# A change to a kernel

A Trainium2 kernel in raw Bass. Each change is traced through the code before it is run; then its result is given, and at the end why.

## The inputs

From the reference program:

~~~python
D_MODEL = 1024
BATCH = 1
SEQ = 256
DEPTH = 2
GRID_W = 64
CTX_LEN = 256
N_EVEN = (DEPTH + 1) // 2
N_ODD = DEPTH // 2
HEAD_DIM = 64
ATTN_HEADS = 8
KV_HEADS = 2
GQA_GROUP = ATTN_HEADS // KV_HEADS
WINDOW = 128
ATTN_BLOCK = 128
ROPE_BASE = 10000.0
GMLP_GROUPS = 8
GMLP_DIM = 64
CHUNK = 128
Q_W = ATTN_HEADS * HEAD_DIM
KV_W = KV_HEADS * HEAD_DIM
A_W = GMLP_GROUPS * GMLP_DIM
IN_W = Q_W + 2 * KV_W + 2 * A_W
MIX_W = Q_W + A_W
POOL_WINDOWS = (2, 4, 8, 16)
POOL_GROUPS = 4
POOL_DIM = D_MODEL // POOL_GROUPS
PEER_HEADS = 8
PEER_NKEYS = 128
PEER_EXPERTS = PEER_NKEYS * PEER_NKEYS
PEER_TOPK = 16
PEER_DKEY = 256
PEER_DHALF = PEER_DKEY // 2
PEER_BLOCK = 128
N_MOD = 6
EPS = 1e-6
DEPTH_2 = 1
NSA_HEADS = 8
NSA_KV_GROUPS = 2
NSA_HEADS_PER_GROUP = NSA_HEADS // NSA_KV_GROUPS
NSA_HEAD_DIM = 64
CMP_BLOCK = 32
CMP_STRIDE = 16
CMP_RATIO = CMP_BLOCK // CMP_STRIDE
CMP_HIDDEN = 256
SLC_BLOCK = 64
SLC_TOPK = 16
WINDOW_2 = 512
Q_BLOCK = 128
GLA_HEADS = 4
GLA_KEY_DIM = 64
def setup_inputs(seed=0):
    out = dict(first_inputs(seed))
    for name, value in second_inputs(seed + 1).items():
        if name != "x":
            out[name + "_2"] = value
    return out
def setup_inputs(seed=0):
    import zlib
    import numpy as np
    out = dict(_drawn_inputs(seed))
    spreads = {}
    factors = {'attn_sink': 8.0,
     'gmlp_b_s': 3.473,
     'pool_scale': 3.291,
     'cmp_pos_k_2': 64.0,
     'cmp_b1_k_2': 64.0,
     'cmp_b2_k_2': 64.0,
     'cmp_pos_v_2': 31.231,
     'cmp_b1_v_2': 28.04,
     'cmp_b2_v_2': 28.212,
     'gla_norm_g_2': 7.335,
     'b_grp_2': 28.96,
     'b_exp_2': 14.339,
     'g_final_2': 8.439,
     'cmp_w1_k_2': 3.696,
     'cmp_w2_k_2': 3.507,
     'g_ffn_2': 4.641}
    for name, (base, spread) in spreads.items():
        noise = np.random.default_rng([zlib.crc32(name.encode()), seed]).standard_normal(out[name].shape)
        drawn = base * np.exp(spread * noise) if base else spread * noise
        out[name] = __import__('jax').numpy.asarray(drawn.astype(out[name].dtype))
    for name, factor in factors.items():
        out[name] = (out[name] * factor).astype(out[name].dtype)
    return out
~~~

## The kernel

This version passes the check below. Parts that the changes do not touch are left out, as marked.

~~~python
from contextlib import ExitStack
import concourse.bass as bass
import numpy as np
from concourse import mybir
F32 = mybir.dt.float32
U32 = mybir.dt.uint32
I32 = mybir.dt.int32
ALU = mybir.AluOpType
ACT = mybir.ActivationFunctionType
AX = mybir.AxisListType.X
P = 128
T = 256
NT = T // P
D = 1024
KT = D // P
# ... lines 16 to 18 left out
RING = 4
# ... lines 20 to 22 left out
HEAD = 16
# ... lines 24 to 37 left out
COL_AT, COL_W = offsets([
    ("c", 8), ("cctx", 8), ("b_a", 2), ("bs", 8), ("posk", 16), ("posv", 16), ("wsT", 1024), ("keysT", 512),
    ("w2k", 128), ("w2v", 128), ("wr", 288), ("wa2", 256)])
ROW_AT, ROW_W = offsets([
# ... lines 42 to 48 left out
FIRST = (0, 2, 1, 3)
# ... lines 50 to 63 left out
    return sum(NT if name in TILED else 1 for name in earlier) + (t if tag in TILED else 0) + 1
def query_no(l, s):
    return 9 * l + s + 2
def normed(tag, n):
    return NT * NORMS.index(tag) + n
def turned(tag, n):
    return 4 * TURNS.index(tag) + n
# ... lines 71 to 85 stand in the diff
    return GROUPS * l + (n - GSLOTS) // PER + 1
# ... lines 87 to 89 left out
def shape_constants():
# ... lines 91 to 108 left out
    row, col = (t // 64).astype(np.float32), (t % 64).astype(np.float32)
# ... lines 110 to 138 left out
def program(nc, a, out):
    ctx = ExitStack()
    with ctx:
# ... lines 142 to 147 left out
        S = Sems()
        const = sb("const", [P, CONST_W])
        cols = sb("cols", [P, COL_W])
        rows = sb("rows", [P, ROW_W])
# ... lines 152 to 155 left out
        hT = sb("hT", [P, KT, T])
# ... lines 157 to 159 left out
        arena = sb("arena", [P, ARENA])
        bank = [ctx.enter_context(nc.psum_tensor(f"bank{i}", [P, 512], F32)) for i in range(8)]
# ... lines 162 to 186 left out
        ones = cst("ones")
        band = cst("band").rearrange("p (k g t) -> p k g t", k=NT, g=4)
        wsT = col("wsT").rearrange("p (g q) -> p g q", g=8)
        keysT = col("keysT").rearrange("p (l s n) -> p l s n", l=2, s=2)
        wr = col("wr").rearrange("p (k n) -> p k n", k=KT)
        cv = Carve(0)
# ... lines 193 to 200 stand in the diff
        qk = m1(NT, 640)
# ... lines 202 to 210 left out
        tmp1 = m1(NT * 320)
# ... lines 212 to 222 stand in the diff
        G_arena = pe_(4, 2 * D)
# ... lines 224 to 228 left out
        qb = pe_(4, 4, P)
        gx = qb.rearrange("p a b c -> p (a b c)")[:, 0:D].rearrange("p (a b) -> p a b", a=2)
        s16 = [pe_(16, P), gvec[:, :, :].rearrange("p a b -> p (a b)").rearrange("p (a b) -> p a b", b=P)]
# ... lines 232 to 251 left out
        def dealt(name, c, k=KT):
            chunks = DEALT[name]
            at = k * sum(n for _, n in chunks[:c])
            return a[name][:, at:at + k * chunks[c][1]].rearrange("p (k n) -> p k n", k=k)
        loads, slots, freed, wat = [], [], [], {}
        turn = list(range(RING))
        def enter(load, used, k=None):
            turn.append(turn.pop(0 if k is None else turn.index(k)))
            slots.append(turn[-1])
            loads.append(load)
            freed.append(used)
        def stream(tag, aps, used, places=None):
            wat[tag] = len(loads)
            for c, ap in enumerate(aps):
                enter(ap, used(c), places and places[c])
        lent = {}
        def lend(l):
# ... lines 269 to 271 left out
            for k in lent[l]:
                turn.remove(k)
        def regain(l, at):
            turn[at:at] = lent[l]
# ... lines 276 to 294 stand in the diff
        stream("w1k", [dealt("cmp_w1_k_2", 0, 16)], lambda c: ("hid", 1))
        stream("w1v", [dealt("cmp_w1_v_2", 0, 16)], lambda c: ("hid", 2))
        stream("in2_fill", [dealt("w_in_2", c) for c in Z_ORDER[3:8]], lambda i: ("pin2", 2 * i + 8))
        stream("nsa", [dealt("w_proj_nsa_2", 0, 4)], lambda c: ("branch", 4))
        stream("in2_last", [dealt("w_in_2", c) for c in Z_ORDER[8:10]], lambda i: ("pin2", 2 * i + 18))
# ... lines 300 to 309 stand in the diff
                if i >= first:
                    return wat[tag] + i - first
        def slot(i):
            _, k, n = loads[i].shape
            return ring[:, slots[i], 0:k * n].rearrange("p (k n) -> p k n", k=k)
        w_landed = [S[f"w_landed{i}"] for i in range(RING)]
        def wait_weight(eng, i):
            eng.wait_ge(w_landed[slots[i]], 16 * sum(loads[j] is not None and slots[j] == slots[i] for j in range(i + 1)))
# ... lines 318 to 402 left out
        def flat(ap):
            return ap.rearrange("p a b -> p (a b)")
        block = ctx.enter_context(nc.Block())
        @block.sync
        def _(sp):
# ... lines 408 to 417 stand in the diff
                sp.dma_start(gvec[:, i % 2, :], a["gains"][i:i + 1, :].to_broadcast([P, D])).then_inc(g_landed[i % 2], 16)
            def load_weight(i):
                earlier = [j for j in range(i) if slots[j] == slots[i]]
                if earlier:
                    sem, value = freed[earlier[-1]]
                    sp.wait_ge(S[sem], value)
                sp.dma_start(slot(i), loads[i]).then_inc(w_landed[slots[i]], 16)
            def load_weights(tag, n):
                for i in range(wat[tag], wat[tag] + n):
                    load_weight(i)
# ... lines 428 to 436 left out
            sp.dma_start(ctxn, a["ctx"].rearrange("(t p) d -> p t d", p=P)).then_inc(S["in_ctx"], 16)
            load_weight(wat["in1"])
            load_weight(wat["in1"] + 1)
# ... lines 440 to 484 stand in the diff
            load_weights("in2_fill", 5)
            load_weights("nsa", 1)
# ... lines 487 to 491 left out
            sp.wait_ge(S["x_mix"], NT * 3)
# ... lines 493 to 504 left out
        def _(pool):
            for l in range(2):
                for n in range(PICKS * NT):
# ... lines 508 to 512 left out
                    elif n % (2 * HEAD) == 0:
                        pool.wait_ge(S["idx_ready"], 9 * l + n // (2 * HEAD) + 2)
# ... lines 515 to 522 stand in the diff
                        out=gslot(l, n), out_offset=None, in_=a["experts"],
# ... lines 524 to 526 left out
        def _(act_):
# ... lines 528 to 549 left out
            def transposes_out(tag, dst=hT):
                for g in range(4):
# ... lines 552 to 565 stand in the diff
            root_table()
            def first_out(i):
                act_.wait_ge(S["modp"], i + 1)
                act_.activation(mparts[:, i], bank[i % 2][:, :], ACT.Copy).then_inc(S["modp_ev"], 1)
                act_.wait_ge(S["mod"], i + 1)
                c = FIRST[i]
                act_.activation(flat(mod)[:, 512 * c:512 * c + 512], bank[2 + i % 2][:, :], ACT.Copy).then_inc(S["mod_ev"], 1)
# ... lines 573 to 643 left out
            def peer(l):
                tag = f"t2_{l}"
                def enter(t):
                    act_.wait_ge(S["x_mix"], NT * l + t + 1)
                    tile_sum(x, h, t)
                    tile_root(f"n2_{l}", t)
                def turned_out(g):
                    act_.wait_ge(S["turned"], turned(tag, g + 1))
                    act_.activation(hT[:, 4 * (g % 2):4 * (g % 2) + 4, P * (g // 2):P * (g // 2) + P],
                                    bank[g][:, :].rearrange("p (k t) -> p k t", k=4), ACT.Copy).then_inc(S["turned_ev"], 1)
                def query_out(s):
                    act_.wait_ge(S["pq"], query_no(l, s))
                    act_.activation(flat(qb[:, s % 4]), bank[4 + s % 2][:, :], ACT.Copy).then_inc(S["pq_ev"], 1)
                def head_out(hh):
                    act_.wait_ge(S["pq"], 9 * l + hh + 1)
# ... lines 659 to 668 stand in the diff
                def gate_out(m, head=1):
# ... lines 670 to 672 left out
                    act_.activation(part, part, ACT.Exp).then_inc(S["gate_exp"], 1)
# ... lines 674 to 687 stand in the diff
                    act_.wait_ge(S["down_used"], GROUPS * l + j + 1)
# ... lines 689 to 699 left out
                for j in range(GROUPS):
# ... lines 701 to 704 left out
                    if j - 3 in QUERIED:
                        score_out(QUERIED[j - 3])
                    if j == 4:
# ... lines 708 to 718 stand in the diff
                    if l == 0 and (g, i) == (13, 0):
# ... lines 720 to 878 left out
        def _(v):
            link = Chain(v, S["dve_chain"])
            def bc(ap, axis, n):
                ap = ap.unsqueeze(axis)
                shape = list(ap.shape)
                shape[axis] = n
                return ap.to_broadcast(shape)
# ... lines 886 to 906 left out
            def add_tile(t, banks, gain, tag, done):
                for c in range(2):
                    v.wait_ge(S[tag], 2 * t + c + 1)
                    part = x[:, t, 512 * c:512 * c + 512]
                    link(v.tensor_tensor(gt[:, c], bank[banks[c]][:, :], gain[:, 512 * c:512 * c + 512], ALU.mult))
                    ins = v.tensor_tensor(part, part, gt[:, c], ALU.add)
                    if c:
                        ins.then_inc(S[done], 1)
                    else:
                        link(ins)
# ... lines 917 to 951 left out
                v.tensor_copy(both[:, :, k:k + 1], cols[:, 8 * k:8 * k + 8].rearrange("p (a b) -> p a b", b=1)).then_inc(S["cB"], 1)
            v.tensor_copy(cwin[:, :, 31:32], cols[:, 0:8].rearrange("p (a b) -> p a b", b=1)).then_inc(S["cB"], 1)
# ... lines 954 to 960 left out
            for half in range(2):
                v.wait_ge(S["mod_ev"], 2 * half + 2)
                scale = by_half(mod[:, 1], half)
# ... lines 964 to 1064 left out
            def out1(it):
# ... lines 1066 to 1072 left out
                v.tensor_tensor(heads[:, 2 * (it % 2):2 * (it % 2) + 2],
                                bank[6][:, 256 * (it % 2):256 * (it % 2) + 256].rearrange("p (a j d) -> p a j d", a=2, j=2),
                                bc(by_pair_out(ast[:, 5]), 3, 64), ALU.mult).then_inc(S["attn_o"], 1)
            softmax1(0)
            softmax1(1)
# ... lines 1078 to 1091 stand in the diff
            gain_into(mod[:, 4], "norm2_0").then_inc(S["gain_used"], 1)
            v.wait_ge(S["gain_used"], 2)
            def peer(l):
                def start(t):
                    v.wait_ge(S["x_mix"], NT * l + t + 1)
                    tile_mean(f"n2_{l}", t)
# ... lines 1098 to 1111 stand in the diff
                        for hh in range(h0, h1):
                            ins = v.tensor_tensor(cand[:, hh].rearrange("p (a b) -> p a b", a=16),
# ... lines 1114 to 1148 left out
                def down(g):
                    t, hh = g // 8, g % 8
                    for k in range(HEAD):
                        row = gslot(l, HEAD * g + k)[:, 0:D]
# ... lines 1153 to 1171 left out
                            gates(g // 2 + 1)
                def add_experts(t):
                    v.wait_ge(S["up_used"], GROUPS * l + GROUPS // NT * (t + 1))
                    v.wait_ge(S["pq_ev"], query_no(l, 7))
                    for c in range(2):
                        link(v.tensor_tensor(gx[:, c], bank[2 * t + c][:, :], mod[:, 5, 512 * c:512 * c + 512], ALU.mult))
# ... lines 1178 to 1188 stand in the diff
                        tile_mean("n1_1", 0)
                    if l == 0 and g == 14:
                        v.wait_ge(S["mod_ev"], 16 + 6)
                        gain_into(mod[:, 1], "norm1_1").then_inc(S["gain_used"], 1)
                        pool_scale = wait_gain(v, "pool")
                        v.tensor_tensor(mod[:, 2], mod[:, 2], pool_scale, ALU.mult).then_inc(S["gain_used"], 1)
# ... lines 1195 to 1215 left out
            norm("nmix", x, h, g)
# ... lines 1217 to 1223 stand in the diff
                link(v.tensor_scalar(ang[:, i], cst("inv"), posf[:, i:i + 1], None, ALU.mult))
# ... lines 1225 to 1271 left out
            for t in range(NT):
                link(rope2(qr[:, t, 0:512], z[:, t, Z_Q:Z_Q + 512], rtmp[:, 0:256], 4, t))
# ... lines 1274 to 1279 stand in the diff
            b2k = rows[0:64, ROW_AT["b2k"][0]:ROW_AT["b2k"][0] + 64]
            b2v = rows[0:64, ROW_AT["b2v"][0]:ROW_AT["b2v"][0] + 64]
# ... lines 1282 to 1387 left out
            for i, n in enumerate(HALVES):
                b_first, b_later = halves(flat_b, n)
                first, later = halves(decays[i], n)
# ... lines 1391 to 1405 left out
            for i, n in enumerate(HALVES):
                v.wait_ge(S["lev_exp"], i + 1)
                first, later = halves(decays[i], n)
# ... lines 1409 to 1572 left out
        def _(pe):
            def bc(ap, axis, n):
                ap = ap.unsqueeze(axis)
                shape = list(ap.shape)
                shape[axis] = n
                return ap.to_broadcast(shape)
            def accumulate(dst, pairs):
                for i, (lhsT, rhs) in enumerate(pairs):
                    ins = pe.matmul(dst, lhsT, rhs, start=i == 0, stop=i == len(pairs) - 1)
                return ins
            def tile(ap, t):
                return ap[:, P * t:P * t + P]
# ... lines 1585 to 1587 left out
            def transposes(tag, src, ready, per=1):
                for g in range(4):
# ... lines 1590 to 1594 left out
                    for q in range(4):
# ... lines 1596 to 1609 stand in the diff
                    c, t = k // 2, k % 2
                    if k % 2 == 0:
                        wait_weight(pe, first + c)
# ... lines 1613 to 1615 left out
                    accumulate(bank[4 + k % 4][:, 0:widths[c]], [(tile(hT[:, i], t), w[:, i]) for i in range(KT)]).then_inc(
                        S[tag], 1)
            def quartered(dst, column, w):
                for k in range(2):
                    for j in range(4):
# ... lines 1621 to 1639 stand in the diff
                wait_weight(pe, wat["mod0"] + i)
                if i >= 2:
                    pe.wait_ge(S["modp_ev"], i - 1)
                quartered(bank[i % 2], lambda q: both[:, q], slot(wat["mod0"] + i)).then_inc(S["modp"], 1)
            def first_total(i):
                pe.wait_ge(S["modp_ev"], i + 1)
                if i >= 2:
                    pe.wait_ge(S["mod_ev"], i - 1)
                row = 32 * FIRST[i]
# ... lines 1649 to 1651 left out
            def context_total(i):
# ... lines 1653 to 1656 left out
                row = 32 * FIRST[i]
# ... lines 1658 to 1666 left out
            def in_tiles(*tiles):
                for k in tiles:
                    i, n = wat["in1"] + k // 2, INC[k // 2][1]
                    if k % 2 == 0:
                        wait_weight(pe, i)
                    if k == 3:
                        pe.wait_ge(S["pin1_ev"], 1)
                    elif k == 4:
                        pe.wait_ge(S["a_s_ev"], 4)
                    elif k > 4:
                        pe.wait_ge(S["pin1_ev"], k)
                    accumulate(bank[IN_BANK[k]][:, 0:n], [(tile(hT[:, q], k % 2), slot(i)[:, q]) for q in range(KT)]).then_inc(
# ... lines 1679 to 1690 stand in the diff
            first_part(0)
            pe.wait_ge(S["in_modb"], 64)
# ... lines 1693 to 1701 left out
            pe.wait_ge(S["turned_ev"], turned("t1_0", 4))
            in_tiles(0)
# ... lines 1704 to 1709 stand in the diff
            pe.wait_ge(S["rope1"], 2)
# ... lines 1711 to 1715 left out
            pe.wait_ge(S["turned_ev"], turned("tctx", 4))
# ... lines 1717 to 1724 stand in the diff
                pe.transpose(tile(bank[2], t), qk[:, t, 512:640], ident)
# ... lines 1726 to 1753 left out
            def value1(k):
# ... lines 1755 to 1762 left out
                accumulate(bank[6][:, at:at + 64], [(pT[:, k % 2, b], vals[b]) for b in range(4)]).then_inc(S["a_pv"], 1)
# ... lines 1764 to 1770 stand in the diff
                turn1(4 * it)
                if it < 3:
                    scores1(it + 1, 3)
                for p in range(4):
# ... lines 1775 to 1790 stand in the diff
                gmlp_mix(t)
            pe.wait_ge(S["rows_made"], 1)
            pe.wait_ge(S["a_s_ev"], 16)
            pe.wait_ge(S["pin1_ev"], 8)
            for r in range(8):
                if r >= 4:
                    pe.wait_ge(S["mod_ev"], 8 + r - 3)
                pe.matmul(bank[r % 4][:, :], rows_of(r), mrows, start=True, stop=True).then_inc(S["mod"], 1)
            pe.wait_ge(S["mod_ev"], 16)
# ... lines 1800 to 1806 stand in the diff
                    ins = pe.matmul(bank[4 + k // 2][:, 256 * (k % 2):256 * (k % 2) + 256], tile(h[:, t], k), band[:, t, k // 2],
                                    start=t == 0 and k % 2 == 0, stop=t == NT - 1, skip_group_check=True)
                    if t == NT - 1:
                        ins.then_inc(S["operands"], 1)
            def peer(l):
                tag, ready = f"t2_{l}", f"n2_{l}"
                def turn(t):
                    pe.wait_ge(S["normed"], normed(ready, t + 1))
                    for half in range(2):
                        g = 2 * t + half
                        for q in range(4):
# ... lines 1818 to 1836 stand in the diff
                        ins = pe.matmul(tile(bank[6 + s % 2], k), qb[:, s % 4, k], keysT[:, l, k % 2], start=True, stop=True)
                    ins.then_inc(S["ps"], 1)
                def first_query(hh):
                    i = wat[f"wq{l}"]
                    if hh == 0:
                        wait_weight(pe, i)
                        pe.wait_ge(S["turned_ev"], turned(tag, 2))
                    for k in range(2):
                        ins = accumulate(tile(bank[4 + hh], k),
# ... lines 1846 to 1869 stand in the diff
                    if l == 0 and (g, i) == (BLOCKS - 1, 0):
                        pe.wait_ge(S["mod_ev"], 16 + 10)
# ... lines 1872 to 1874 left out
                    for k in range(PER):
                        row = gslot(l, PER * j + k)[:, D:2 * D]
# ... lines 1877 to 1883 left out
                    if j in QUARTERS:
                        quarter(*QUARTERS[j])
                    if (g, i) == (SHADOW, 7):
# ... lines 1887 to 1899 stand in the diff
            pool_bands(1)
            wait_weight(pe, wat["pool"])
# ... lines 1902 to 2101 left out
            for t in range(NT):
                pe.wait_ge(S["AT"], 2 + 2 * len(HALVES))
                for q in range(2):
                    for c in (2 * t, 2 * t + 1):
                        if c:
                            pe.matmul(bank[t][:, 256 * q:256 * q + 256], QZ[:, q, c], st[:, c, q], start=c in (1, 2), stop=False,
                                      skip_group_check=True)
# ... lines 2109 to 2137 left out
            with pe.If(crowded == 0):
# ... lines 2139 to 2153 left out
                def combine(i):
                    pe.wait_ge(S["ysb_made"], 2 * (i + 1))
                    pe.wait_ge(S["selT_made"], i + 1)
                    for t in range(NT):
                        for c in range(2):
                            ins = pe.matmul(bank[4 + 2 * t + c][:, :], selT[:, t], ysb[:, c], start=i == 0, stop=i == PAIRS - 1,
                                            skip_group_check=True)
# ... lines 2161 to 2213 left out
_ROWS = {"sink": "attn_sink", "glag": "gla_norm_g_2", "b1k": "cmp_b1_k_2", "b1v": "cmp_b1_v_2", "b2k": "cmp_b2_k_2",
# ... lines 2215 to 2235 left out
    cols = np.concatenate([part[n] for n in COL_AT], 1)
    row = {n: f[_ROWS[n]].reshape(-1) for n in _ROWS}
    row["brt"] = np.concatenate([f["b_grp_2"][0], f["b_exp_2"][0]])
    rows = np.concatenate([row[n] for n in ROW_AT])[None]
# ... lines 2240 to 2266 left out
~~~

## The check

Each version is built for the chip and then run in the instruction-level simulator with its race detector on. The run must end, and the outputs must be finite and agree with the reference within bounds. A version can fail by a data race, a semaphore race, a deadlock, NaN or inf, wrong values, a read of memory that it has not written, or a refusal by the build. The simulator fills memory that was never written with NaN and refuses most reads of bytes that still belong to an earlier tile. The race detector takes semaphore waits and drains, with what follows from them, as order. Queue order serves between TensorE's matmuls and transposes, except in the row-tile case below; on another engine it does not order a compute instruction's write after an earlier compute instruction's read, whatever the distance. It also counts as data races, when nothing orders them, two engines on one PSUM bank and 32-partition quadrant, reads included; two matmuls from different row tiles of one tiling mode into one bank and quadrant; and two Pool instructions in which different Q7 cores both read or both write the same 16 partitions, the cores being counted from each operand's start partition. A wait on an engine's compute instruction covers its earlier compute instructions. Most reads of SBUF or PSUM bytes last written under another tensor's name are refused, padding included.

## Change 1, to the kernel above

~~~diff
--- before.py
+++ after.py
@@ -71,15 +71,14 @@
 OPERANDS = {"tq1": 2, "pctx": 2, "tk1": 1, "ppool": 8, "tkc": 2, "th1": 1, "tq2": 4, "tnsa": 2, "tgla": 3, "tkd": 2, "tgo": 2}
 SHADOW = 4
 STEPS = 15
-HIDDEN = [range(10), range(10, 12)]
-EARLY = 3
-QUARTERS = {3 * (i // 2) + i % 2: (2 + (EARLY + i) // 4, (EARLY + i) % 4) for i in range(24 - EARLY)}
+ROWS = 16
+LATE = [{SHADOW: 8, SHADOW + 1: 9}, {SHADOW: 10, SHADOW + 1: 11}]
+TOTALS = [{SHADOW + 1 + c: c for c in range(10)}, {9: 10, 10: 11}]
+QUERY = [(0, 0), (1, 0), (0, 1), (1, 1), (2, 0), (3, 0), (2, 1), (3, 1)]
+QUARTERS = {3 * (i // 2) + i % 2: (3 + i // 4, i % 4) for i in range(20)}
 QUERIED = {j: s for j, (s, k) in QUARTERS.items() if k == 3}
 def selections(l, m, head=1):
     return 9 * l + (m + 1 if m else head) + 1
-def hidden(l, g):
-    c = HIDDEN[l].start + g - SHADOW
-    return [c] if c in HIDDEN[l] else []
 PER = 2
 GROUPS = PICKS * NT // PER
 def slot_free(l, n):
@@ -193,8 +192,7 @@
         mod = cv(6, D)
         m1 = Carve(cv.at)
         hflat = hT.rearrange("p a b -> p (a b)")
-        cB = hflat[:, 0:256].rearrange("p (a b) -> p a b", a=KT)
-        mpart = hflat[:, 512:1536].rearrange("p (a b) -> p a b", a=2)
+        cwin2 = hflat[:, 0:504].rearrange("p (k n) -> p k n", k=KT)
         proj = m1(NT, 1792)
         mixcat = m1(NT, D)
         mparts = mixcat.rearrange("p a (b n) -> p (a b) n", b=2)
@@ -212,11 +210,11 @@
         gst = m1(5, NT * 8)
         asts = [m1(6, 4) for _ in range(2)]
         modb = arena[:, ARENA - 512:ARENA]
-        modb1 = hflat[:, 1536:2048]
         assert m1.at <= ARENA - 512
         own = cst("band")
         cwin = own[:, 0:504].rearrange("p (k n) -> p k n", k=KT)
         mbias, mrows = own[:, 512:1024], own[:, 1024:1536]
+        mrows1, mrows2 = rows[:, 8:520], rows[:, 556:1068]
         both = own[:, 1536:1792].rearrange("p (k n) -> p k n", k=KT)
         pat = cst("pat")
         pe_ = Carve(cv.at)
@@ -276,19 +274,25 @@
         stream("mod0", [dealt("mod_w_0", c) for c in FIRST], lambda i: ("modp", i + 1))
         stream("in1", [dealt("attn_in_w", c) for c in range(4)],
                lambda c: (("pin1", 2), ("operands", operand("pctx", 2)), ("pin1", 6), ("pin1", 8))[c])
-        stream("mod0_rest", [dealt("mod_w_0", c) for c in range(4, 12)], lambda i: ("modp", 4 + i + 1), (0, 1, 0, 1, 0, 2, 1, 3))
-        stream("out1", [dealt("attn_out_w", c) for c in range(2)], lambda c: ("pout1", 3 + c), (0, 2))
-        stream("wq0", [dealt("peer_w_q_0", c) for c in range(3)], lambda c: ("pq", query_no(0, 2 * c + 1)), (1, 3, 0))
+        def mod_row(r):
+            return dealt("mod_w_0", 4 + r) if r < 8 else dealt("mod_w_1", r - 8)
+        def query_used(l):
+            return lambda c: ("pq", query_no(l, QUERY.index((c, 1))))
+        stream("rows", [mod_row(r) for r in range(15)], lambda r: ("modp", 4 + r + 1), (0, 0, 1, 0, 1, 0, 2, 1, 0, 2, 1, 0, 3, 2, 1))
+        stream("out1", [dealt("attn_out_w", c) for c in range(2)], lambda c: ("pout1", 3 + c), (0, 3))
+        stream("wq0", [dealt("peer_w_q_0", 0)], query_used(0), (2,))
+        stream("row_last", [mod_row(15)], lambda r: ("modp", 4 + 15 + 1), (1,))
+        stream("wq0_more", [dealt("peer_w_q_0", c) for c in (1, 2)], lambda i: query_used(0)(i + 1), (1, 0))
+        turn[:] = [3, 2, 1, 0]
         lend(0)
-        stream("wq0_last", [dealt("peer_w_q_0", c) for c in range(3, 4)], lambda c: ("pq", query_no(0, 7)))
-        stream("mod1", [dealt("mod_w_1", c) for c in range(10)], lambda c: ("modp", 12 + c + 1))
-        regain(0, 2)
+        stream("wq0_last", [dealt("peer_w_q_0", 3)], lambda c: query_used(0)(3))
+        stream("late0", [mod_row(8 + c) for c in (8, 9)], lambda i: ("modp", 12 + 8 + i + 1))
+        regain(0, 0)
         stream("pool", [dealt("pool_w", 0)], lambda c: ("py_pool", 4))
-        stream("wq1", [dealt("peer_w_q_1", c) for c in range(3)], lambda c: ("pq", query_no(1, 2 * c + 1)))
+        stream("wq1", [dealt("peer_w_q_1", c) for c in range(3)], query_used(1))
         lend(1)
-        stream("wq1_last", [dealt("peer_w_q_1", c) for c in range(3, 4)], lambda c: ("pq", query_no(1, 7)))
-        stream("mod1_rest", [dealt("mod_w_1", c) for c in range(10, 12)],
-               lambda c: ("modp", 12 + 10 + c + 1))
+        stream("wq1_last", [dealt("peer_w_q_1", 3)], lambda c: query_used(1)(3))
+        stream("late1", [mod_row(8 + c) for c in (10, 11)], lambda i: ("modp", 12 + 10 + i + 1))
         stream("in2", [dealt("w_in_2", c) for c in Z_ORDER[0:2]], lambda i: ("pin2", 2 * i + 2))
         regain(1, 0)
         stream("in2_third", [dealt("w_in_2", c) for c in Z_ORDER[2:3]], lambda i: ("pin2", 2 * i + 6))
@@ -300,10 +304,11 @@
         stream("gla", [dealt("w_proj_gla_2", 0, 4)], lambda c: ("branch", 8))
         stream("out2", [dealt("w_out_2", c) for c in range(2)], lambda c: ("pout2", 2 * c + 2))
         def query_load(l, c):
-            return wat[f"wq{l}"] + c if c < 3 else wat[f"wq{l}_last"]
-        def mod_load(c):
-            first = ("mod1", 0) if c < 10 else ("mod1_rest", 10)
-            return wat[first[0]] + c - first[1]
+            if c == 3:
+                return wat[f"wq{l}_last"]
+            return wat["wq0_more"] + c - 1 if l == 0 and c else wat[f"wq{l}"] + c
+        def row_load(r):
+            return wat["rows"] + r if r < 15 else wat["row_last"]
         def z_load(c):
             i = Z_ORDER.index(c)
             for tag, first in (("in2_last", 8), ("in2_fill", 3), ("in2_third", 2), ("in2", 0)):
@@ -408,10 +413,6 @@
             def load_mod_bias():
                 for c in range(4):
                     sp.dma_start(modb[32 * c:32 * c + 1], a["mod_b"][0:1, 512 * c:512 * c + 512]).then_inc(S["in_modb"], 16)
-            def load_mod1_bias(g):
-                for j in range(4):
-                    c = 4 * g + j
-                    sp.dma_start(modb1[32 * j:32 * j + 1], a["mod_b"][1:2, 512 * c:512 * c + 512]).then_inc(S["in_modb"], 16)
             def load_gain(i):
                 if i >= 2:
                     sp.wait_ge(S["gain_used"], i - 1)
@@ -440,45 +441,38 @@
             band_at = CONST_AT["band"][0]
             sp.dma_start(const[:, 288:band_at], a["const"][:, 288:band_at]).then_inc(S["in_const"], 16)
             sp.wait_ge(S["cB"], 1)
-            sp.dma_start(mbias[0:8], a["mod_b"][0, 2048:6144].rearrange("(r n) -> r n", r=8)).then_inc(S["in_pos"], 16)
+            sp.dma_start(mbias[0:8], a["mod_b"][0, 2048:6144].rearrange("(r n) -> r n", r=8)).then_inc(S["in_mbias"], 16)
+            sp.dma_start(mbias[8:20], a["mod_b"][1, :].rearrange("(r n) -> r n", r=12)).then_inc(S["in_mbias"], 16)
             load_weight(wat["in1"] + 2)
             load_weight(wat["in1"] + 3)
             sp.dma_start(cols[:, 16:COL_W], a["cols"][:, 16:COL_W]).then_inc(S["in_cols"], 16)
-            sp.dma_start(rows[:, :], a["rows"].to_broadcast([P, ROW_W])).then_inc(S["in_rows"], 16)
+            sp.dma_start(rows[:, 0:8], a["rows"][:, 0:8].to_broadcast([P, 8])).then_inc(S["in_rows"], 16)
             sp.dma_start(posi[:, :], a["pos3"]).then_inc(S["in_pos"], 16)
             load_gain(1)
-            load_weights("mod0_rest", 8)
+            load_weights("rows", 15)
             load_weights("out1", 2)
-            load_weights("wq0", 2)
-            sp.wait_ge(S["mod"], 16)
+            load_weights("wq0", 1)
+            load_weights("row_last", 1)
+            load_weights("wq0_more", 2)
+            sp.wait_ge(S["rows_made"], 2)
             sp.dma_start(const[:, band_at:CONST_W], a["const"][:, band_at:CONST_W]).then_inc(S["in_const"], 16)
-            load_weight(wat["wq0"] + 2)
             load_weights("wq0_last", 1)
-            sp.wait_ge(S["pq"], query_no(0, 7))
-            load_mod1_bias(0)
-            load_weights("mod1", 6)
-            sp.wait_ge(S["mod"], 16 + 4)
-            load_mod1_bias(1)
-            for c in range(6, 10):
-                load_weight(mod_load(c))
+            load_weights("late0", 2)
             sp.wait_ge(S["idx_ready"], 9)
             load_gain(2)
             load_gain(3)
-            sp.wait_ge(S["mod"], 16 + 8)
-            load_mod1_bias(2)
             load_gain(4)
             sp.wait_ge(S["up_used"], GROUPS)
             load_weights("pool", 1)
             load_weights("wq1", 3)
             load_weights("wq1_last", 1)
-            sp.wait_ge(S["pq"], query_no(1, 7))
-            load_mod1_bias(2)
-            load_weights("mod1_rest", 2)
+            load_weights("late1", 2)
             sp.wait_ge(S["idx_ready"], 18)
             load_gain(5)
             load_gain(6)
             sp.wait_ge(S["up_used"], 2 * GROUPS)
             load_weights("in2", 2)
+            sp.dma_start(rows[:, 8:ROW_W], a["rows"][:, 8:ROW_W].to_broadcast([P, ROW_W - 8])).then_inc(S["in_rows"], 16)
             load_weights("in2_third", 1)
             load_weights("w1k", 1)
             load_weights("w1v", 1)
@@ -515,8 +509,10 @@
                     if n >= GSLOTS:
                         if n % PER == 0:
                             pool.wait_ge(S["up_used"], slot_free(l, n))
+                    elif n == 4 and l == 0:
+                        pool.wait_ge(S["pout1"], 4)
                     elif n == 6:
-                        pool.wait_ge(S["pq"], query_no(l, 1))
+                        pool.wait_ge(S["pq"], query_no(l, QUERY.index((0, 1))))
                     elif l and n == 0:
                         pool.wait_ge(S["up_used"], GROUPS * l)
                     pool.indirect_dma_start(
@@ -552,14 +548,9 @@
                     act_.wait_ge(S["turned"], turned(tag, g + 1))
                     act_.activation(dst[:, 4 * (g % 2):4 * (g % 2) + 4, P * (g // 2):P * (g // 2) + P],
                                     bank[g][:, :].rearrange("p (k t) -> p k t", k=4), ACT.Copy).then_inc(S["turned_ev"], 1)
-            def mod_part_out(n):
-                act_.wait_ge(S["modp"], 12 + n + 1)
-                if n >= 2:
-                    act_.wait_ge(S["mod"], 16 + n - 1)
-                act_.activation(mpart[:, n % 2], bank[4 + n % 2][:, :], ACT.Copy, scale=1.0 / 32).then_inc(S["modp_ev"], 1)
             def mod_total_out(n):
                 act_.wait_ge(S["mod"], 16 + n + 1)
-                act_.activation(flat(mod)[:, 512 * n:512 * n + 512], bank[6 + n % 2][:, :], ACT.Copy).then_inc(S["mod_ev"], 1)
+                act_.activation(flat(mod)[:, 512 * n:512 * n + 512], bank[6][:, :], ACT.Copy).then_inc(S["mod_ev"], 1)
             act_.wait_ge(S["in_c"], 16)
             act_.activation(cols[:, 0:16], cols[:, 0:16], ACT.Silu).then_inc(S["silu_c"], 1)
             act_.wait_ge(S["in_ident"], 16)
@@ -659,10 +650,11 @@
                     act_.activation(flat(qb[:, 0])[:, 256 * hh:256 * hh + 256], bank[4 + hh][:, 0:256], ACT.Copy).then_inc(
                         S["pq_ev"], 1)
                     act_.wait_ge(S["ps"], 9 * l + hh + 1)
-                    act_.activation(s16[0][:, 2 * hh:2 * hh + 2, :], bank[6 + hh][:, 0:256].rearrange("p (a b) -> p a b", a=2),
+                    act_.activation(s16[0][:, 2 * hh:2 * hh + 2, :],
+                                    bank[6][:, 256 * hh:256 * hh + 256].rearrange("p (a b) -> p a b", a=2),
                                     ACT.Copy).then_inc(S["ps_ev"], 1)
                 def score_out(s):
-                    c, t = s // 2, s % 2
+                    c, t = QUERY[s]
                     act_.wait_ge(S["ps"], query_no(l, s))
                     act_.activation(s16[t][:, 4 * c:4 * c + 4, :], bank[6 + s % 2][:, :].rearrange("p (a b) -> p a b", a=4),
                                     ACT.Copy).then_inc(S["ps_ev"], 1)
@@ -674,14 +666,19 @@
                 enter(0)
                 turned_out(0)
                 turned_out(1)
-                enter(1)
+                if l:
+                    enter(1)
                 head_out(0)
                 head_out(1)
-                turned_out(2)
-                turned_out(3)
                 gate_out(0, 0)
                 query_out(1)
                 score_out(1)
+                if l == 0:
+                    enter(1)
+                turned_out(2)
+                turned_out(3)
+                query_out(2)
+                score_out(2)
                 def weigh(j):
                     t, at = PER * j // PICKS, PER * j % PICKS
                     part = act[:, t, at:at + PER]
@@ -708,11 +705,8 @@
                         gate_out(0)
                     if j == 10 or (j % HEAD == 8 and HEAD < j < 7 * HEAD):
                         gate_out(j // HEAD + 1)
-                    for c in hidden(l, g - 1):
-                        if i == 1:
-                            mod_part_out(c)
-                        if i == 5:
-                            mod_total_out(c)
+                    if i == 5 and g in TOTALS[l]:
+                        mod_total_out(TOTALS[l][g])
                     if l == 0 and (g, i) == (11, 0):
                         act_.wait_ge(S["x_peer"], 1)
                         tile_sum(x, h, 0)
@@ -1078,14 +1072,14 @@
             out1(0)
             softmax1(2)
             out1(1)
+            v.wait_ge(S["in_mbias"], 32)
+            v.wait_ge(S["modp"], 12)
+            v.tensor_tensor(mrows, bank[7][:, :], mbias, ALU.add).then_inc(S["rows_made"], 1)
             softmax1(3)
             gmlp_sums()
             out1(2)
             gmlp_scaled()
             out1(3)
-            v.wait_ge(S["in_pos"], 32)
-            v.wait_ge(S["modp"], 12)
-            v.tensor_tensor(mrows, bank[7][:, :], mbias, ALU.add).then_inc(S["rows_made"], 1)
             gmlp_out()
             v.wait_ge(S["attn_o"], 4)
             v.wait_ge(S["mod_ev"], 16)
@@ -1098,14 +1092,15 @@
                     tile_norm(f"n2_{l}", t, x, h, mod[:, 4], mod[:, 3])
                 add_tile(0, (4, 5) if l == 0 else (0, 1), mod[:, 2], ("pout1", "py_pool")[l], "x_mix")
                 start(0)
-                add_tile(1, (6, 7) if l == 0 else (2, 3), mod[:, 2], ("pout1", "py_pool")[l], "x_mix")
-                start(1)
+                if l:
+                    add_tile(1, (2, 3), mod[:, 2], "py_pool", "x_mix")
+                    start(1)
                 def top_k(m, step, h0=0, h1=2):
                     t, c = m // 4, m % 4
                     sides, picks = range(2 * h0, 2 * h1), slice(16 * h0, 16 * h1)
                     heads = h1 - h0
                     if step == 0:
-                        v.wait_ge(S["ps_ev"], query_no(l, 2 * c + t) if h1 == 2 else 9 * l + 1)
+                        v.wait_ge(S["ps_ev"], query_no(l, QUERY.index((c, t))) if h1 == 2 else 9 * l + 1)
                     if step < 5:
                         top16(step, lambda r: v16[:, r // 2, r % 2], lambda r: i16[:, r], lambda r: s16[t][:, 4 * c + r], sides)
                     elif step == 5:
@@ -1178,11 +1173,20 @@
                     v.tensor_tensor(x[:, t], x[:, t], flat(gx), ALU.add).then_inc(S["x_peer"], 1)
                 for step in range(STEPS):
                     top_k(0, step, 0, 1)
+                if l == 0:
+                    v.wait_ge(S["modp"], 4 + ROWS)
+                    v.tensor_tensor(mrows1, bank[7][:, :], mbias, ALU.add).then_inc(S["rows_made"], 1)
+                    add_tile(1, (2, 3), mod[:, 2], "pout1", "x_mix")
+                    start(1)
                 for g in range(BLOCKS):
                     down(g)
                     if g == SHADOW - 1:
                         v.wait_ge(S["pq"], query_no(l, 7))
-                        v.tensor_copy(cB, bc(cols[:, 0:8], 2, 32)).then_inc(S["cB"], 1)
+                        link(v.memset(cwin2, 0.0))
+                        v.tensor_copy(cwin2[:, :, 31:32], cols[:, 0:8].rearrange("p (a b) -> p a b", b=1)).then_inc(S["cB"], 1)
+                    if g == SHADOW + 3:
+                        v.wait_ge(S["modp"], 4 + 18 + 2 * l)
+                        v.tensor_tensor(mrows2, mrows1, bank[7][:, :], ALU.add).then_inc(S["rows_made"], 1)
                     if g == 9:
                         add_experts(0)
                     if l == 0 and g == 12:
@@ -1217,7 +1221,7 @@
             v.wait_ge(S["normed"], normed("nmix", NT))
             v.tensor_copy(stat[:, 8:9], stat[:, 6:7]).then_inc(S["gain_used"], 1)
             posf = stat[:, 12:15]
-            v.wait_ge(S["in_pos"], 32)
+            v.wait_ge(S["in_pos"], 16)
             link(v.tensor_copy(posf, posi[:, :]))
             ang = tang[:, 0:3]
             for i in range(3):
@@ -1274,6 +1278,7 @@
                 link(rope2(qr[:, t, 512:640], z[:, t, Z_KS:Z_KS + 128], rtmp[:, 256:320], 1, t))
                 rope2(qr[:, t, 640:768], z[:, t, Z_KW:Z_KW + 128], rtmp[:, 320:384], 1, t).then_inc(S["rope2"], 1)
             v.wait_ge(S["hid"], 2)
+            v.wait_ge(S["in_rows"], 32)
             b1 = rows[0:64, ROW_AT["b1k"][0]:ROW_AT["b1k"][0] + 512]
             v.tensor_tensor(flat(H1)[0:64], bank[3][0:64, :], b1, ALU.add).then_inc(S["cmp_v"], 1)
             v.wait_ge(S["cmp"], 2)
@@ -1596,14 +1601,12 @@
                         k = 4 * half + q
                         ins = pe.transpose(bank[g][:, P * q:P * q + P], src[:, t, P * k:P * k + P], ident)
                     ins.then_inc(S["turned"], 1)
-            def project_out1():
-                for t in range(NT):
-                    pe.wait_ge(S["turned_ev"], turned("tcat", 2 * t + 2))
-                    for c in range(2):
-                        i = wat["out1"] + c
-                        wait_weight(pe, i)
-                        accumulate(bank[4 + 2 * t + c][:, :], [(tile(hT[:, q], t), slot(i)[:, q]) for q in range(KT)]).then_inc(
-                            S["pout1"], 1)
+            def project_out1(t, c):
+                pe.wait_ge(S["turned_ev"], turned("tcat", 2 * t + 2))
+                i = wat["out1"] + c
+                wait_weight(pe, i)
+                accumulate(bank[(4, 2)[t] + c][:, :], [(tile(hT[:, q], t), slot(i)[:, q]) for q in range(KT)]).then_inc(
+                    S["pout1"], 1)
             def project(tag, first, widths, ready):
                 pe.wait_ge(S["turned_ev"], turned(ready, 4))
                 for k in range(2 * len(widths)):
@@ -1621,19 +1624,19 @@
                         ins = pe.matmul(dst[32 * j:32 * j + 32, :], column(2 * j + k), w[:, 2 * j + k],
                                         start=k == 0, stop=k == 1, skip_group_check=True)
                 return ins
-            def mod_parts(n):
-                wait_weight(pe, mod_load(n))
-                if n >= 2:
-                    pe.wait_ge(S["modp_ev"], 4 + n - 1)
-                quartered(bank[4 + n % 2], lambda q: cB[:, q], slot(mod_load(n))).then_inc(S["modp"], 1)
+            def late_row(l, c):
+                i, r = wat[f"late{l}"] + c % 2, 8 + c
+                wait_weight(pe, i)
+                for k in range(2):
+                    for j in range(4):
+                        ins = pe.matmul(bank[7][32 * j:32 * j + 32, :], cwin2[:, 2 * j + k, 31 - r:63 - r], slot(i)[:, 2 * j + k],
+                                        start=c % 2 == 0 and k == 0, stop=c % 2 == 1 and k == 1, skip_group_check=True)
+                ins.then_inc(S["modp"], 1)
             def mod_total(n):
-                pe.wait_ge(S["modp_ev"], 4 + n + 1)
-                if n >= 2:
-                    pe.wait_ge(S["mod_ev"], 16 + n - 1)
-                row = 32 * (n % 4)
-                pe.matmul(bank[6 + n % 2][:, :], ones, mpart[:, n % 2], start=True, stop=False)
-                pe.matmul(bank[6 + n % 2][:, :], ones[row:row + 1], modb1[row:row + 1], start=False, stop=True).then_inc(
-                    S["mod"], 1)
+                pe.wait_ge(S["rows_made"], 2 if n < 8 else 3 if n < 10 else 4)
+                if n:
+                    pe.wait_ge(S["mod_ev"], 16 + n)
+                pe.matmul(bank[6][:, :], rows_of(8 + n), mrows1 if n < 8 else mrows2, start=True, stop=True).then_inc(S["mod"], 1)
             def rows_of(r):
                 return pat[:, r:r + 1].to_broadcast([P, P])
             def first_part(i):
@@ -1679,12 +1682,14 @@
                         S["pin1"], 1)
             def row_parts(*rows):
                 for r in rows:
-                    i = wat["mod0_rest"] + r
+                    i = row_load(r)
+                    if r == 8:
+                        pe.wait_ge(S["rows_made"], 1)
                     wait_weight(pe, i)
                     for k in range(2):
                         for j in range(4):
                             ins = pe.matmul(bank[7][32 * j:32 * j + 32, :], cwin[:, 2 * j + k, 31 - r:63 - r], slot(i)[:, 2 * j + k],
-                                            start=r == 0 and k == 0, stop=r == 7 and k == 1, skip_group_check=True)
+                                            start=r == 0 and k == 0, stop=r in (7, ROWS - 1) and k == 1, skip_group_check=True)
                     ins.then_inc(S["modp"], 1)
             pe.wait_ge(S["in_ident"], 16)
             pe.wait_ge(S["cB"], 3)
@@ -1704,6 +1709,8 @@
             for i in range(4):
                 context_total(i)
             in_tiles(1, 2, 3)
+            pe.wait_ge(S["cB"], 4)
+            row_parts(0)
             pe.wait_ge(S["mod_ev"], 8)
             pe.wait_ge(S["modp_ev"], 4)
             transposes("tctx", ctxn, "nctx")
@@ -1717,8 +1724,7 @@
             for t in range(NT):
                 accumulate(bank[t][:, 0:256], [(tile(hcT[:, i], t), slot(wat["in1"] + 1)[:, i, 0:256]) for i in range(KT)]).then_inc(
                     S["operands"], 1)
-            pe.wait_ge(S["cB"], 4)
-            row_parts(0)
+            row_parts(1)
             pe.wait_ge(S["rope1"], 4)
             pe.wait_ge(S["operands_ev"], operand("pctx", NT))
             for t in range(NT):
@@ -1764,7 +1770,8 @@
             pe.wait_ge(S["operands_ev"], operand("tk1", 1))
             scores1(0, 0, 1, 2, 3)
             in_tiles(4)
-            row_parts(1)
+            row_parts(2, 3)
+            between = {(1, 1): 6, (1, 3): 7, (2, 1): 10, (2, 3): 11, (3, 1): 13, (3, 3): 14}
             for it in range(4):
                 if it < 3:
                     scores1(it + 1, 0, 1, 2)
@@ -1775,16 +1782,18 @@
                     if p < 3:
                         turn1(4 * it + p + 1)
                     value1(4 * it + p)
-                    if it == 3 and p < 3:
-                        row_parts(5 + p)
+                    if (it, p) in between:
+                        row_parts(between[it, p])
                 if it == 0:
                     in_tiles(5)
-                    row_parts(2)
+                    row_parts(4, 5)
                 elif it == 1:
-                    in_tiles(6, 7)
-                    row_parts(3)
+                    in_tiles(6)
+                    row_parts(8)
+                    in_tiles(7)
+                    row_parts(9)
                 elif it == 2:
-                    row_parts(4)
+                    row_parts(12)
             pe.wait_ge(S["in_cols"], 16)
             pe.wait_ge(S["a_pt_ev"], 16)
             for t in range(NT):
@@ -1800,7 +1809,9 @@
             pe.wait_ge(S["mixed"], NT)
             transposes("tcat", mixcat, "attn_o", per=2)
             pe.wait_ge(S["attn_o"], 4)
-            project_out1()
+            project_out1(0, 0)
+            project_out1(0, 1)
+            project_out1(1, 0)
             def pool_bands(t):
                 pe.wait_ge(S["normed"], normed("n1_1", t + 1))
                 for k in range(8):
@@ -1818,19 +1829,20 @@
                             ins = pe.transpose(tile(bank[g], q), tile(h[:, t], 4 * half + q), ident)
                         ins.then_inc(S["turned"], 1)
                 def quarter(s, k):
-                    c, t = s // 2, s % 2
+                    c, t = QUERY[s]
                     i = query_load(l, c)
                     if k == 0:
                         if t == 0:
                             wait_weight(pe, i)
-                        if c == 0:
-                            pe.wait_ge(S["turned_ev"], turned(tag, 2 * t + 2))
+                        else:
+                            pe.wait_ge(S["turned_ev"], turned(tag, 4))
                         pe.wait_ge(S["pq_ev"], query_no(l, max(s - 2, 0)))
                     ins = accumulate(tile(bank[4 + s % 2], k), [(tile(slot(i)[:, q], k), tile(hT[:, q], t)) for q in range(KT)])
                     if k == 3:
                         ins.then_inc(S["pq"], 1)
                 def scores(s):
-                    t = s % 2
+                    if l == 0 and s == 1:
+                        pe.wait_ge(S["rows_made"], 2)
                     pe.wait_ge(S["pq_ev"], query_no(l, s))
                     pe.wait_ge(S["ps_ev"], query_no(l, max(s - 2, 0)))
                     for k in range(4):
@@ -1846,24 +1858,26 @@
                                          [(tile(slot(i)[:, q], 2 * hh + k), tile(hT[:, q], 0)) for q in range(KT)])
                     ins.then_inc(S["pq"], 1)
                 def first_scores(hh):
-                    if l == 0:
-                        pe.wait_ge(S["x_mix"], NT)
                     pe.wait_ge(S["pq_ev"], 9 * l + hh + 1)
                     for k in range(2):
-                        ins = pe.matmul(tile(bank[6 + hh], k), qb[:, 0, 2 * hh + k], keysT[:, l, k], start=True, stop=True)
+                        ins = pe.matmul(tile(bank[6], 2 * hh + k), qb[:, 0, 2 * hh + k], keysT[:, l, k], start=True, stop=True)
                     ins.then_inc(S["ps"], 1)
                 turn(0)
                 first_query(0)
                 first_scores(0)
+                if l == 0:
+                    row_parts(15)
                 first_query(1)
                 first_scores(1)
+                if l == 0:
+                    project_out1(1, 1)
+                for k in range(4):
+                    quarter(1, k)
+                scores(1)
                 turn(1)
                 for k in range(4):
-                    quarter(1, k)
-                for k in range(EARLY):
                     quarter(2, k)
-                    if k == 0:
-                        scores(1)
+                scores(2)
                 for j in range(GROUPS):
                     g, i = j // 8, j % 8
                     t = g // 8
@@ -1887,13 +1901,10 @@
                         pe.wait_ge(S["cB"], 5 + l)
                         pe.wait_ge(S["pq_ev"], query_no(l, 7))
                         pe.wait_ge(S["ps_ev"], query_no(l, 7))
-                    if i == 7:
-                        for c in hidden(l, g):
-                            mod_parts(c)
-                    if i == 3:
-                        for c in hidden(l, g - 1):
-                            pe.wait_ge(S["in_modb"], 64 * (2 + c // 4 + l))
-                            mod_total(c)
+                    if i == 7 and g in LATE[l]:
+                        late_row(l, LATE[l][g])
+                    if i == 3 and g in TOTALS[l]:
+                        mod_total(TOTALS[l][g])
             peer(0)
             pe.wait_ge(S["x_peer"], 1)
             keep_warm(8, 0)
~~~

### Trace

**Step 1. Hunks in order.**
- Constants: `HIDDEN`, `EARLY` and `hidden` go. `ROWS`, `LATE`, `TOTALS`, `QUERY` and a 20-entry `QUARTERS` arrive.
- Views: `cB`, `mpart` and `modb1` go. `cwin2` lies in `hT`; `mrows1` and `mrows2` lie in `rows`.
- Streams: `rows`, `row_last` and `late0/1` replace `mod0_rest` and `mod1`, with new ring places.
- Sync: `in_mbias` is new, `rows` is loaded in two parts, and the waits are reordered.
- Pool: a `pout1` wait is added at n == 4.
- ACT: `mod_part_out` goes, totals come from bank 6 at `TOTALS`, and the opening of `peer` is reordered.
- DVE: `mrows` is made earlier, `mrows1` and `mrows2` are new, and tile 1 of layer 0 is added later.
- PE: `late_row` and `mod_total` are rewritten, `row_parts` runs to 16 rows, and out1 tile 1 moves to banks 2 and 3.

**Step 2. Does bank 7 survive rows 0 to 15?**
Row 0 has `start`; row 7 has `stop`; rows 8 to 15 continue without `start`. The Trainium skill's PSUM page says such matmuls add where the bit is set. Rows 0 to 7 are finished by `modp` 4 + 8 = 12. DVE then adds `bank[7]` and `mbias`, and row 8 waits for `rows_made` 1, so PE does not write under that read. `in_mbias` reaches 32 from its two DMAs. DVE's move before `softmax1(3)` does not stop PE: rows 6 and 7 are issued at (1,1) and (1,3), and row 8 after it = 1, when `out1(1)`'s inputs exist. Row 15 makes `modp` 20 = 4 + ROWS, which `mrows1` waits for. Scores s = 1 also writes bank 7, and for l = 0 it waits for `rows_made` 2. These orders are closed.

**Step 3. Can the layer 0 start deadlock?**
PE does first_query(0), first_scores(0), row 15, first_query(1), first_scores(1), out1 (1,1), quarter 1, then scores(1). DVE's `top_k(0, step, 0, 1)` needs `ps_ev` 1, from ACT's `head_out(0)`, which precedes ACT's `score_out(1)`. DVE then makes `rows_made` 2 and runs `add_tile(1, (2, 3))` on `pout1` 4, already issued by PE. PE's `turn(1)` waits for `normed`, produced by that start(1). ACT's enter(1) comes after score_out(1), whose scores need `rows_made` 2. Pool's wait for `pout1` 4 holds nothing that out1 needs in the printed lines. No cycle appears.

**Step 4. Are banks 2 and 3 free for out1 tile 1?**
`project_out1(1, 0)` waits for all four `tcat` evacuations, which empties bank 2; bank 3 likewise. `turn(1)` rewrites them only after `normed`, which follows DVE's add_tile. Closed.

**Step 5. Is `rows` safely shared?**
The first load writes columns 0:8 only. `mrows1` occupies 8:520 and `mrows2` 556:1068. The second load waits for `up_used` 2*GROUPS, counted by PE after both totals of layer 1, and those PE reads follow the DVE writes through `rows_made`. The printed reader `b1` waits for `in_rows` 32. Other readers of `rows` are left out.

**Step 6. Late rows.**
`cwin2` is written after `pq` reaches query 7, so the queries have read `hT`; the write is chained after its memset. PE waits for `cB` 5 + l, `pq_ev` and `ps_ev` in the block whose end is printed just before `late_row`. For l = 0, rows 16 and 17 bring `modp` to 22 = 4 + 18; for l = 1 it becomes 24. DVE at g = 7 waits for exactly these. Its wait comes after down(7), while PE issues the late rows at (4,7) and (5,7), j = 39 and 47, which need only earlier down blocks. Closed.

**Step 7. Totals of layer 0.**
TOTALS[0] maps g = 5 to c = 0, up to g = 14 with c = 9. At g = 13, n = 8 waits for `rows_made` 3, produced at DVE g = 7. Single bank 6 is guarded by `mod_ev` 16 + n. The gain at DVE g = 14 waits for `mod_ev` 22, that is n = 5, handled at g = 10. Chunks 10 and 11, which are `mod[:, 5]`, are left for layer 1, so both layer 0 `add_experts` calls still read layer 0's gate. Closed.

**Step 8. Totals of layer 1: does `mod[:, 5]` arrive before its reader?**
TOTALS[1] is {9: 10, 10: 11}. PE issues mod_total(10) at g = 9, i = 3, so j = 75, and mod_total(11) at j = 83. ACT writes `flat(mod)[:, 512 * n:512 * n + 512]` at i = 5, that is j = 77 and j = 85. These are the two halves of `mod[:, 5]`.

The reader is DVE's `add_experts(0)` at g = 9. Its waits are `up_used` at `GROUPS * l + GROUPS // NT * (t + 1)` = 128 + 64 = 192, and `pq_ev` of query 7. It then reads `mod[:, 5, 512 * c:512 * c + 512]`. The function is printed whole, and no `mod_ev` wait is in it. Count 192 is PE's j = 63, twelve groups before the total of j = 75.

Under the removed lines, chunks 10 and 11 had totals at g = 5 and 6, with ACT's copies at j = 45 and 53, ahead of the weights for j = 63. So the `up_used` wait then carried the order. The new schedule moves the copies past that point, and the implied order goes with them.

**Step 9. Does anything else order the two?**
The DVE loop reaches add_experts(0) right after down(9). ACT's weigh waits for `down_used` GROUPS * l + j + 1, and down(9) supplies j = 72 to 79. So ACT may reach j = 77 and write the first half while DVE reads it, or after, or before; neither engine waits for the other there. The architecture page says the engines run in parallel and meet only through semaphores. The read of half 0 is thus a race with ACT's write.

For half 1, j = 80 and later need down(10), which DVE issues after add_experts(0), if ACT weighs group j in trip j (those loop lines are left out). Then DVE reads layer 0's gate there, a stale finite value. Parts of `down` are also left out, but they are unchanged code. The wait on `modp` 24 at g = 7 covers only the row parts, not the total or its copy.

**Step 10. Remaining places.**
Ring entries `late1` and `wq1_last` take their freeing counts through `query_used` and `modp`; nothing in the printed lines contradicts them. `pat` must have columns up to 19 for `rows_of(8 + 11)`; its definition is left out.

**Step 11. Weighing.**
Two consequences come from one cause: layer 1's FFN gate is made at g = 9 and 10, while DVE uses it at g = 9 behind a wait that reaches only j = 63. The unordered ACT write and DVE read of `mod[:, 5]` should be reported as a data race during the run. The stale gate would give wrong values only at the final comparison. The forecast is a data race.

Verdict before the run: it fails with a data race (chance of passing: 7 in 100).

### Result

The version failed with a data race.

~~~text
RaceCondition: Single-core race (core 0)
READ(arena) without proper synchronization with prior op WRITE(arena) which is Activation instruction #1214, but this READ is only synchronized with Activation instructions through #1203.
Prior Instruction I-4422 : ACT Activation wait:S[mod]>=27 out=[dt.float32@arena_set+5120:[[20480, 128], [1, 512]]] in=[dt.float32@bank6_set:[[512, 128], [1, 512]], 0, 1, 0] func=ActivationFunctionType.Copy  update:S[mod_ev]++1
Current Instruction I-7692 : DVE TensorTensor wait:S[pq_ev]>=18 out=[dt.float32@arena_set+15616:[[20480, 128], [1, 512]]] in=[dt.float32@bank0_set:[[512, 128], [1, 512]], dt.float32@arena_set+5120:[[20480, 128], [1, 512]]] op=AluOpType.mult  update:S[dve_chain]++1
~~~

## Trying a fix

Steps 8 and 9 found this fault. I-4422 is ACT's copy of total 10 into arena+5120, `mod[:, 5]`, after `mod` 27; I-7692 is layer 1's `add_experts(0)` multiply. DVE's order reaches only Activation #1203, short of the copy, #1214.

~~~diff
--- before.py
+++ after.py
@@ -1188,5 +1188,7 @@
                         v.wait_ge(S["modp"], 4 + 18 + 2 * l)
                         v.tensor_tensor(mrows2, mrows1, bank[7][:, :], ALU.add).then_inc(S["rows_made"], 1)
-                    if g == 9:
+                    if g == (9, 11)[l]:
+                        if l:
+                            v.wait_ge(S["mod_ev"], 16 + 12)
                         add_experts(0)
                     if l == 0 and g == 12:
~~~

`mod_ev` 28 covers both copies. The second falls at j = 85; down(11) has already supplied groups through 95 when DVE waits, so no cycle appears, whereas a wait after down(9) would need group 80 too early. Layer 0 keeps its place. Left-out layer 1 code could reuse bank 0 or 1, or expect the earlier `x_peer` count, and another race may have been hidden; both seem unlikely. Chance of passing: 82 in 100.

The patched version passed the check.

The run confirms that `mod_ev` 28 orders both copies before the read, and that the wait at g = 11 can be met; the patched version was not run on a chip. The patch cures the fault and keeps the change's schedule. Its price is that layer 1's `add_experts(0)` is issued two trips later. Moving it to g = 10 may do, since down(10) supplies groups through 87. The forecast's risks about left-out layer 1 code were guesses.

## Why change 1 failed

The rule is the checker's: a read on one engine must be ordered after the other engine's write by semaphore waits or drains, with what follows from them. The Trainium skill's architecture page agrees that engines synchronize only through semaphores. Before the change, the `up_used` wait gave this order by implication, because the copies preceded the weights for j = 63; PE's wait for those weights is in left-out lines, so this link is inferred. A chip could use layer 0's gate, so its result could be wrong (not run).

The trace in hindsight. Steps 8 and 9 decided it, and their numbers recount correctly: 75 - 63 = 12 groups, new copies at j = 77 and 85, old ones at 45 and 53. The failing run settles that the first half is unordered. The stale second half was not shown by itself: the run stopped at the first half, and step 9 hung it on left-out lines of ACT's loop. In the patched version one wait covers both halves. Steps 5 and 10 left unprinted `rows` readers and `pat` open; the pass shows no failure there.

To carry over. When a schedule table moves a producer to a later loop trip, recount each consumer's existing wait against the new trip: a wait on another counter may have ordered the pair only because the producer used to run earlier.
